# A change to a kernel

A Trainium2 kernel in raw Bass. Each change is traced through the code before it is run; then its result is given, and at the end why.

## The inputs

From the reference program:

~~~python
D_MODEL = 2048
BATCH = 1
SEQ = 256
DEPTH = 1
N_META = 16
BLOCK = 128
PAD = BLOCK - N_META
EPS = 1e-6
NEG = -1e30
FOX_HEADS = 8
FOX_HEAD_DIM = D_MODEL // 16
FOX_WIDTH = FOX_HEADS * FOX_HEAD_DIM
CONV_CH = D_MODEL // 2
CONV_K = 3
GLA_HEADS = 4
GLA_DK = D_MODEL // 16
GLA_DV = D_MODEL // 8
GLA_RANK = 16
GLA_TAU = 16.0
D_FF = D_MODEL * 11 // 4
MLP_CONV_K = 3
SPLIT_SIZES = (FOX_WIDTH, FOX_WIDTH, FOX_WIDTH, FOX_HEADS,
               CONV_CH, CONV_CH, CONV_CH,
               GLA_HEADS * GLA_DK, GLA_HEADS * GLA_DK, GLA_HEADS * GLA_DV, GLA_HEADS * GLA_DV, GLA_RANK,
               D_MODEL, D_MODEL, D_MODEL)
N_IN = sum(SPLIT_SIZES)
SPLIT_POINTS = tuple(sum(SPLIT_SIZES[:i + 1]) for i in range(len(SPLIT_SIZES) - 1))
FOX_F_START = 3 * FOX_WIDTH
kernel_name = 'hybrid_fox_shortconv_gla_block'
_drawn_inputs = setup_inputs
def setup_inputs(seed: int = 0) -> dict:
    key = jax.random.key(seed)
    ks = jax.random.split(key, 20)
    def nrm(k, shape, scale):
        return jax.random.normal(k, shape, jnp.float32) * scale
    w_in = nrm(ks[3], (DEPTH, D_MODEL, N_IN), D_MODEL ** -0.5)
    w_in = w_in.at[:, :, FOX_F_START:FOX_F_START + FOX_HEADS].multiply(0.1)
    return {
        'x': nrm(ks[0], (BATCH, SEQ, D_MODEL), 1.0),
        'meta_tokens': nrm(ks[1], (N_META, D_MODEL), 1.0),
        'norm1_g': 1.0 + nrm(ks[2], (DEPTH, D_MODEL), 0.1),
        'w_in': w_in,
        'fox_b_f': 3.0 + nrm(ks[4], (DEPTH, FOX_HEADS), 0.1),
        'gate_b': nrm(ks[5], (DEPTH, 3 * D_MODEL), 0.01),
        'conv_w': nrm(ks[6], (DEPTH, CONV_K, CONV_CH), CONV_K ** -0.5),
        'gla_w_g2': nrm(ks[7], (DEPTH, GLA_RANK, GLA_HEADS * GLA_DK), GLA_RANK ** -0.5),
        'gla_b_g': nrm(ks[8], (DEPTH, GLA_HEADS * GLA_DK), 0.1),
        'gla_norm_g': 1.0 + nrm(ks[9], (DEPTH, GLA_HEADS * GLA_DV), 0.1),
        'w_a_o': nrm(ks[10], (DEPTH, FOX_WIDTH, D_MODEL), FOX_WIDTH ** -0.5),
        'w_b_o': nrm(ks[11], (DEPTH, CONV_CH, D_MODEL), CONV_CH ** -0.5),
        'w_c_o': nrm(ks[12], (DEPTH, GLA_HEADS * GLA_DV, D_MODEL), (GLA_HEADS * GLA_DV) ** -0.5),
        'w_o': nrm(ks[13], (DEPTH, D_MODEL, D_MODEL), D_MODEL ** -0.5),
        'norm2_g': 1.0 + nrm(ks[14], (DEPTH, D_MODEL), 0.1),
        'w_up': nrm(ks[15], (DEPTH, D_MODEL, 2 * D_FF), D_MODEL ** -0.5),
        'mlp_conv_w': nrm(ks[16], (DEPTH, MLP_CONV_K, 2 * D_FF), MLP_CONV_K ** -0.5),
        'w_down': nrm(ks[17], (DEPTH, D_FF, D_MODEL), D_FF ** -0.5),
        'final_norm_g': 1.0 + nrm(ks[18], (D_MODEL,), 0.1),
    }
def setup_inputs(seed=0):
    import zlib
    import numpy as np
    out = dict(_drawn_inputs(seed))
    spreads = {}
    factors = {'fox_b_f': 50.656, 'gate_b': 24.155, 'gla_b_g': 4.522}
    for name, (base, spread) in spreads.items():
        noise = np.random.default_rng([zlib.crc32(name.encode()), seed]).standard_normal(out[name].shape)
        drawn = base * np.exp(spread * noise) if base else spread * noise
        out[name] = __import__('jax').numpy.asarray(drawn.astype(out[name].dtype))
    for name, factor in factors.items():
        out[name] = (out[name] * factor).astype(out[name].dtype)
    return out
~~~

## The kernel

This version passes the check below. Parts that the changes do not touch are left out, as marked.

~~~python
from contextlib import ExitStack
import concourse.bass as bass
from concourse import mybir
ALU = mybir.AluOpType
ACT = mybir.ActivationFunctionType
F32 = mybir.dt.float32
F32R = mybir.dt.float32r
AX_X = mybir.AxisListType.X
P = 128
EPS = 1e-6
NEG = -1e30
SLOTS = 4
# ... lines 13 to 17 left out
    def __init__(self, prev, trips, segments, double=()):
        self.trips, self.n = trips, sum(segments)
        self.parts = [2 if m in double else 1 for m in range(len(segments))]
        self.base = prev.base + prev.trips * prev.n if prev else SLOTS
# ... lines 22 to 40 left out
def hybrid_layer(nc, x, meta_tokens, norm1_g, w_in, fox_b_f, gate_b, conv_w, gla_w_g2, gla_b_g,
# ... lines 42 to 44 left out
    META = meta_tokens.shape[0]
    T = META + SEQ
    KT = D // P
    FH = fox_b_f.shape[1]
    CONV_K, CH = conv_w.shape[1:]
    FW = w_a_o.shape[1]
    RANK, GK = gla_w_g2.shape[1:]
    GH = GK // P
    GV = w_c_o.shape[1]
    DFF = w_down.shape[1]
    FT = DFF // P
    BKT = FW // P
    Q0 = META - (CONV_K - 1)
    NQ = T - Q0
    QM = META - Q0
# ... lines 60 to 82 left out
    BR = Phase(None, GH, [4] * 9, double=(3,))
# ... lines 84 to 92 left out
    NCV = CONV_K * CH // P
# ... lines 94 to 97 left out
    with ExitStack() as ctx:
        def sem(name):
            return ctx.enter_context(nc.semaphore(name))
        keep = ExitStack()
        def sb(name, shape, dt=F32, scope=None):
            return (scope or keep).enter_context(nc.sbuf_tensor(name, shape, dt))
        ps = ctx.enter_context(nc.psum_tensor("ps", [P, 8, 512], F32))
        AUX = [ps[:, 4 + b, :] for b in range(4)]
# ... lines 106 to 111 left out
        hT = sb("hT", [P, KT, T])
        par = sb("par", [P, 2 * KT + 3 * KT + 8 + GH])
        cvw = sb("cvw", [P, CONV_K, CH // P])
# ... lines 115 to 121 stand in the diff
        newt = sb("newt", [P, T])
        rinv = newt
        rstd = sb("rstd", [P, T])
# ... lines 125 to 129 left out
        bf = sb("bf", [FH, 1])
# ... lines 131 to 144 left out
        fmin = sb("fmin", [FH, T], F32, pro)
        flog = sb("flog", [FH, T], F32, pro)
# ... lines 147 to 152 left out
        br_out = ExitStack()
        bo_h = sb("bo_h", [P, 3, BKT, NQ], F32R, br_out)
        bo_l = sb("bo_l", [P, 3, BKT, NQ], F32R, br_out)
# ... lines 156 to 165 stand in the diff
        fv = sb("fv", [P, 2, T], F32, brt)
        fk = sb("fk", [P, 2, T], F32, brt)
# ... lines 168 to 174 stand in the diff
        psum_row = sb("psum_row", [P, 2, 3], F32, brt)
        pinv = sb("pinv", [P, 2, 3], F32, brt)
        gates = ExitStack()
# ... lines 178 to 184 stand in the diff
        kdtok0 = sb("kdtok0", [META, P], F32, brt)
        gvt = sb("gvt", [P, 2, DV], F32, brt)
        gvt0 = sb("gvt0", [META, DV], F32, brt)
        att = sb("att", [P, T], F32, brt)
        state = sb("state", [P, 2, DV], F32, brt)
        cc, ch = fv[:, :, 0:NC], fk[:, :, 0:NC]
# ... lines 191 to 195 left out
        ql = sb("ql", [P, LV, T], F32, early)
        kl = sb("kl", [P, LV, T], F32, early)
        lprod = kl[:].rearrange("p l t -> p (l t)")[:, 0:NA + NB]
# ... lines 199 to 206 stand in the diff
        brt.close()
        gtt = ExitStack()
        mix_h = sb("mix_h", [P, KT, NQ], F32R, gtt)
# ... lines 210 to 224 left out
        NG = D // DCOLS
# ... lines 226 to 243 left out
        const_set, mask_step = sem("const_set"), sem("mask_step")
# ... lines 245 to 252 left out
        z_ps, z_abs, z_min, z_exp, z_log, f_log = (sem(n) for n in ("z_ps", "z_abs", "z_min", "z_exp", "z_log", "f_log"))
        gate_ready = sem("gate_ready")
        b_ready = sem("b_ready")
        c_ready, ctok_ps, ctok_copied = sem("c_ready"), sem("ctok_ps"), sem("ctok_copied")
# ... lines 257 to 259 left out
        kd_ready, off_ready, tri_ready, qe_ready = sem("kd_ready"), sem("off_ready"), sem("tri_ready"), sem("qe_ready")
        kd_ps, kdtok_ready, gv_ps, gvt_ready = sem("kd_ps"), sem("kdtok_ready"), sem("gv_ps"), sem("gvt_ready")
        off_ps, tri_ps, st0_ps, st1_ps = sem("off_ps"), sem("tri_ps"), sem("st0_ps"), sem("st1_ps")
# ... lines 263 to 269 stand in the diff
        h2_hi, h2_lo, h2_squared, h2sq_sum = (sem(n) for n in ("h2_hi", "h2_lo", "h2_squared", "h2sq_sum"))
        r2_ps, r2_step, r2_inv, r2_root = sem("r2_ps"), sem("r2_step"), sem("r2_inv"), sem("r2_root")
        gate_conv, gate_silu, act_full, act_hi, act_lo = (sem(n) for n in ("gate_conv", "gate_silu", "act_full", "act_hi_ok", "act_lo_ok"))
# ... lines 273 to 294 left out
        def _(sp):
# ... lines 296 to 313 left out
            for i in range(BR.trips):
                for p_, col in enumerate((SC_C, SC_H, SC_B)):
                    branch_panels(i, p_, col)
                    if i + p_ == 0:
                        for at, src, rows in ((N2, norm2_g[0], KT),
                                              (GB, gate_b[0], 3 * KT), (GN, gla_norm_g[0], 8), (BG, gla_b_g[0], GH)):
                            sp.dma_start(prow[at:at + rows, 0, :], src.rearrange("(a b) -> a b", b=P)).then_inc(par_in, 16)
# ... lines 321 to 326 left out
                for q in range(4):
                    sp.wait_ge(lo_ready, BR.before(i, 12 + q))
# ... lines 329 to 348 left out
            for i in range(DN.trips):
                for q in range(DN.n):
# ... lines 351 to 357 left out
                    if i == 0 and q == SLOTS:
                        sp.wait_ge(set_free[1], DN_SET[1])
                        sp.dma_start(gf[:].rearrange("p g n -> p (g n)"), final_norm_g.partition_broadcast(P)).then_inc(gf_in, 16)
            for n, (g, b) in enumerate(((0, 0), (1, 0), (NG - 1, 0), (0, 1), (NG - 1, 1))):
# ... lines 362 to 365 left out
        def _(pool):
            nc.gpsimd.memset(ident[:], 0.0).then_inc(const_set, 1)
            pool.wait_ge(const_set, 1)
            nc.gpsimd.affine_select(out=ident[:], in_=ident[:], compare_op=ALU.not_equal, fill=1.0, base=0,
                                    pattern=[[-1, P]], channel_multiplier=1).then_inc(const_set, 1)
# ... lines 371 to 384 stand in the diff
                     (blocks(blockd[:, META:T], 2, SB), P // SB, SB, SB)]
            for level, at in ((32, 0), (16, NA), (8, NA + 2 * P)):
                right = blocks(lmask[:, at:at + 2 * P], 2, 2 * level)[:, :, :, level:]
# ... lines 388 to 390 left out
            for n, (view, count, step, keys) in enumerate(masks):
# ... lines 392 to 394 left out
                nc.gpsimd.affine_select(out=view, in_=view, compare_op=ALU.is_ge, fill=0.0, base=0,
                                        pattern=[[0, chunks_], [-step, count], [0, width]], channel_multiplier=1).then_inc(mask_step, 1)
                pool.wait_ge(mask_step, 3 * n + 2)
                nc.gpsimd.affine_select(out=view, in_=view, compare_op=ALU.is_ge, fill=0.0, base=keys - 1,
                                        pattern=[[0, chunks_], [step, count], [0, width]], channel_multiplier=-1).then_inc(mask_step, 1)
            pool.wait_ge(narrow_zero, 2)
            pool.wait_ge(landed[2], 16)
            nc.gpsimd.dma_start(nw[:, :, 0:FH], wi[:, FOX_F:FOX_F + FH].rearrange("(k p) n -> p k n", p=P)).then_inc(narrow_in, 16)
            nc.gpsimd.dma_start(nw[:, :, FH:FH + RANK],
                                wi[:, GLA_LR:GLA_LR + RANK].rearrange("(k p) n -> p k n", p=P)).then_inc(narrow_in, 16)
            for j in range(4):
                nc.gpsimd.dma_start(wg2[NWC * j + FH:NWC * j + FH + RANK, :], gla_w_g2[0]).then_inc(wg2_in, 16)
# ... lines 407 to 412 stand in the diff
                nc.gpsimd.tensor_tensor(ybuf[:, g], ybuf[:, g], gf[:, g].unsqueeze(1).broadcast_to([P, 2, DCOLS]),
                                        ALU.mult).then_inc(y_gained, 1)
        @block.scalar
        def _(act):
            def round_panel(ph, i, q):
# ... lines 418 to 420 left out
                nc.scalar.copy(hi[:, s, :], raw[:, s, :]).then_inc(hi_ready, 1)
# ... lines 422 to 424 left out
            act.wait_ge(const_set, 3)
            nc.scalar.activation(warm[:], ones[:, 0:1], ACT.Sqrt)
            act.wait_ge(g1_ps, 1)
            nc.scalar.copy(g1[:], ps[:, 2, 0:KT]).then_inc(g1_ok, 1)
# ... lines 429 to 452 left out
            def first_branch(q):
# ... lines 454 to 465 left out
                if q == 7:
                    act.wait_ge(small_in, 16)
                    act.wait_ge(z_min, 1)
# ... lines 469 to 473 left out
                    ins.then_inc(z_abs, 1)
                if q == 8:
                    act.wait_ge(f_abs, 1)
                    nc.scalar.activation(flog[:], flog[:], ACT.Exp, scale=-1.0)
                    act.wait_ge(z_abs, 1)
                    nc.scalar.activation(lall[:], lall[:], ACT.Exp, scale=-1.0).then_inc(z_exp, 1)
                if q == 9:
                    act.wait_ge(z_exp, 1)
                    nc.scalar.activation(flog[:], flog[:], ACT.Ln, bias=ones[0:FH, 0:1]).then_inc(f_log, 1)
                    nc.scalar.activation(lall[:], lall[:], ACT.Ln, bias=ones[:, 0:1]).then_inc(z_log, 1)
            def mixers(i, q):
# ... lines 485 to 501 left out
                if q == 8:
                    act.wait_ge(kd_ps, i + 1)
                    nc.scalar.copy(kdtok0[:], AUX[0][0:META, 0:P])
                    nc.scalar.copy(kdtok[:], AUX[0][:, P:2 * P]).then_inc(kdtok_ready, 1)
                if q == 11:
                    act.wait_ge(gv_ps, i + 1)
                    nc.scalar.copy(gvt[:].rearrange("p c v -> p (c v)"), AUX[2][:, 0:2 * DV])
                    nc.scalar.copy(gvt0[:], AUX[3][0:META, 0:DV]).then_inc(gvt_ready, 1)
                if q == 13:
                    act.wait_ge(st0_ps, i + 1)
                    nc.scalar.copy(state[:, 0, :], AUX[3][:, 0:DV]).then_inc(st0_ready, 1)
                if q == 15:
                    act.wait_ge(go_ps, i + 1)
                    nc.scalar.activation(osq[:], ps[:, 5:8:2, Q0:T], ACT.Square)
                    for e in range(2):
                        ins = nc.scalar.activation(on[:, e, :], AUX[1 + 2 * e][:, Q0:T], ACT.Copy,
                                                   scale=par[:, bass.ds(i * 2 + (GN + e), 1)])
                    ins.then_inc(go_copied, 1)
                if q == 17:
                    act.wait_ge(vt_ps, i + 1)
                    nc.scalar.copy(vtok[:].rearrange("p c h d -> p (c h d)"), AUX[2])
                    nc.scalar.copy(vtok0[:].rearrange("p h d -> p (h d)"), AUX[1][0:META, 0:2 * P]).then_inc(vtok_ready, 1)
# ... lines 524 to 533 stand in the diff
                    for rows, a, b, t in ((P, 0, T, 0), (P, T, T + META + P, 1), (QM, T + META + P, 432, 2)):
                        ins = nc.scalar.activation(sc[0:rows, h, a:b], sc[0:rows, h, a:b], ACT.Exp,
                                                   bias=nmax[0:rows, h, t:t + 1], accum_out=psum_row[0:rows, h, t:t + 1])
                    ins.then_inc(p_exp, 1)
# ... lines 538 to 555 stand in the diff
                    if i + q > 0:
                        round_panel(BR, i, q + LOOK)
                    if i == 0 and q < SCQ:
# ... lines 559 to 563 left out
                    if q == SCQ - 1:
                        act.wait_ge(ob_full, i + 1)
                        nc.scalar.copy(bo_h[:, 1, bass.ds(i * 2, 2), :], cy).then_inc(ob_hi, 1)
            def gate_trip(i, first):
                for q in range(GT.n):
# ... lines 569 to 580 left out
                    if q == GT.n - 1:
                        act.wait_ge(mix_full, i + 1)
                        nc.scalar.copy(mix_h[:, bass.ds(i * 2, 2), :], mixf[:]).then_inc(mix_hi, 1)
# ... lines 584 to 586 left out
            with act.Fori(0, WO.trips) as i:
                for q in range(WO.n):
                    round_panel(WO, i, q + LOOK)
                    if q % 4 == 3:
                        pair = q // 4
                        act.wait_ge(set_free[pair], i + (WO_SET[pair] + 1))
                        nc.scalar.activation(osqm[:], hT[:, bass.ds(i * 4 + 2 * pair, 2), Q0:T], ACT.Square).then_inc(h2_squared, 1)
# ... lines 594 to 598 left out
            def up_trip(i, first):
                for q in range(UP.n):
# ... lines 601 to 607 left out
                    if q == UP.n - 1:
                        act.wait_ge(act_full, i + 1)
                        nc.scalar.copy(act_h[:, bass.ds(i * 2, 2), :], yu[:]).then_inc(act_hi, 1)
# ... lines 611 to 656 left out
        def _(dve):
            chain = [0, 0, 0]
            def link(ins):
                chain[2] += 1
                ins.then_inc(vec, 1)
            def linked(i):
                dve.wait_ge(vec, i * chain[1] + (chain[0] + chain[2]))
# ... lines 664 to 672 left out
            def split_panel(ph, i, q):
                s = ph.slot(q)
                dve.wait_ge(hi_ready, ph.panel(i, q) + 1)
                nc.vector.tensor_tensor(lo[:, s, :], raw[:, s, :], hi[:, s, :].bitcast(F32),
                                        ALU.subtract).then_inc(lo_ready, 1)
            def pair_done(ph, i, q):
                dve.wait_ge(panel_used, ph.panel(i, q) + 1)
            def root_step(i, n):
                link(nc.vector.tensor_tensor(newt[:, 0:n], rstd[:, 0:n], rstd[:, 0:n], ALU.mult))
                linked(i)
                link(nc.vector.scalar_tensor_tensor(out=newt[:, 0:n], in0=newt[:, 0:n], scalar=-0.5, in1=var[:, 0:n],
                                                    op0=ALU.mult, op1=ALU.mult))
                linked(i)
                link(nc.vector.scalar_tensor_tensor(out=rstd[:, 0:n], in0=newt[:, 0:n], scalar=1.5, in1=rstd[:, 0:n],
                                                    op0=ALU.add, op1=ALU.mult))
                linked(i)
            def evacuate(dst, ph, i, q, st, n, a=0):
# ... lines 690 to 696 stand in the diff
            nc.vector.tensor_reduce(fsel[:], ident[:].rearrange("p (j r) -> p r j", r=NWC)[:, 0:FH, :], AX_X, ALU.add).then_inc(sel_ready, 1)
            nc.vector.tensor_reduce(msel[:], ident[:].rearrange("p (c m) -> p m c", m=META), AX_X, ALU.add).then_inc(sel_ready, 1)
            nc.vector.memset(sst[:], 1.0)
            nc.vector.memset(psum_row[:], 1.0)
            nc.vector.memset(gqk[:, 0, 0:Q0], 0.0)
            link(nc.vector.memset(every[:], 0.0))
            linked(0)
            link(nc.vector.memset(subs(every[:])[:, :, 0:1], 1.0))
# ... lines 705 to 722 left out
            def first_branch(q):
# ... lines 724 to 751 left out
                if q == 6:
# ... lines 753 to 759 left out
                    ins.then_inc(z_min, 1)
                if q == 10:
                    dve.wait_ge(z_min, 1)
                    dve.wait_ge(f_log, 1)
                    nc.vector.tensor_tensor_scan(crow[:], fmin[:], flog[:], 0.0, ALU.add, ALU.subtract).then_inc(c_ready, 1)
                    dve.wait_ge(z_log, 1)
                    for g in range(GH):
                        for a, b in ((0, META), (META, META + P), (META + P, T)):
                            ins = nc.vector.tensor_tensor_scan(ball[:, g, a:b], zall[:, g, a:b], lall[:, g, a:b], 0.0, ALU.add, ALU.subtract)
                        ins.then_inc(b_ready, 1)
                if q == SCQ - 1:
                    dve.wait_ge(mask_step, 21)
                    dve.wait_ge(c_ready, 1)
                    dve.wait_ge(b_ready, GH)
            def mixers(i, q):
# ... lines 775 to 791 stand in the diff
                                                      ALU.subtract)
                    if q == 2:
                        ins.then_inc(tri_sub, 1)
                if q == 3:
                    for n, level in enumerate(LEVELS):
                        a = 0 if level == META // 2 else META
                        own = bh[:, a:T].rearrange("p (i t) -> p i t", t=2 * level)
                        nc.vector.tensor_tensor(ql[:, n, a:T].rearrange("p (i t) -> p i t", t=2 * level), own,
                                                own[:, :, level - 1:level].broadcast_to([P, (T - a) // (2 * level), 2 * level]),
                                                ALU.subtract)
                    nc.vector.tensor_scalar(kd[:, 0:META], bh[:, 0:META], bh[:, META - 1:META], None, ALU.subtract)
                    nc.vector.tensor_scalar(kd[:, META:META + P], bh[:, META:META + P], bh[:, META + P - 1:META + P], None,
                                            ALU.subtract).then_inc(off_sub, 1)
                if q == 5:
# ... lines 806 to 820 left out
                    nc.vector.tensor_tensor(qe[:], gqk[:, 0, :], eb[:], ALU.mult).then_inc(qe_ready, 1)
# ... lines 822 to 847 left out
                if q == 13:
# ... lines 849 to 852 left out
                    nc.vector.tensor_tensor(att[:, META:T], att[:, META:T], lprod[:, 0:2 * P], ALU.add).then_inc(att_ready, 1)
                    dve.wait_ge(st0_ready, i + 1)
                    dve.wait_ge(st1_ps, i + 1)
                    nc.vector.scalar_tensor_tensor(out=state[:, 1, :], in0=state[:, 0, :], scalar=eb[:, META + P - 1:META + P],
                                                   in1=AUX[2][:, 0:DV], op0=ALU.mult, op1=ALU.add).then_inc(st1_ready, 1)
                if q == 16:
                    dve.wait_ge(go_copied, i + 1)
                    nc.vector.tensor_tensor(osq[:, 0, :], osq[:, 0, :], osq[:, 1, :], ALU.add).then_inc(gsq_sum, 1)
                if q == 18:
                    dve.wait_ge(gstat_ps, i + 1)
                    link(nc.vector.tensor_scalar(var[:, 0:NQ], AUX[0][:, 0:NQ], 1.0 / DV, EPS, ALU.mult, ALU.add))
                    linked(0)
                    nc.vector.reciprocal(rinv[:, 0:NQ], var[:, 0:NQ]).then_inc(gstat_inv, 1)
                if q == 20:
# ... lines 867 to 869 left out
                    link(nc.vector.tensor_tensor(on, on, rstd[:, 0:NQ].unsqueeze(1).broadcast_to([P, 2, NQ]), ALU.mult))
                if q in (21, 22):
# ... lines 872 to 888 stand in the diff
                    ins.then_inc(smax_ready, 1)
                if q == 24:
                    for h in range(2):
                        dve.wait_ge(p_exp, i * 2 + (h + 1))
                        link(nc.vector.reciprocal(pinv[:, h, :], psum_row[:, h, :]))
                        linked(0)
                        for rows, a, b, t in ((P, 0, T, 0), (P, T, T + META + P, 1), (QM, T + META + P, 432, 2)):
                            ins = nc.vector.tensor_scalar(sc[0:rows, h, a:b], sc[0:rows, h, a:b], pinv[0:rows, h, t:t + 1],
                                                          None, ALU.mult)
                        ins.then_inc(p_ready, 1)
# ... lines 899 to 912 left out
                if q == 30:
                    dve.wait_ge(oa_hi, i + 1)
                    nc.vector.tensor_tensor(bo_l[:, 0, bass.ds(i * 2, 2), :], ps[:, 5:8:2, Q0:T],
                                            bo_h[:, 0, bass.ds(i * 2, 2), :].bitcast(F32), ALU.subtract).then_inc(oa_lo, 1)
# ... lines 917 to 929 left out
            def conv_branch(i, q):
# ... lines 931 to 953 left out
                if q == SCQ - 1:
# ... lines 955 to 957 left out
                    nc.vector.tensor_tensor(bo_l[:, 1, bass.ds(i * 2, 2), :], cy,
                                            bo_h[:, 1, bass.ds(i * 2, 2), :].bitcast(F32), ALU.subtract).then_inc(bo_lo, 1)
# ... lines 960 to 972 left out
            def gate_trip(i, first):
                if not first:
                    trip(1)
                for q in range(GT.n):
# ... lines 977 to 995 left out
                    if q == 17:
# ... lines 997 to 999 left out
                        nc.vector.tensor_tensor(mixf[:], mixf[:], mixt[:], ALU.add).then_inc(mix_full, 1)
                        dve.wait_ge(mix_hi, i + 1)
                        nc.vector.tensor_tensor(mix_l[:, bass.ds(i * 2, 2), :], mixf[:],
                                                mix_h[:, bass.ds(i * 2, 2), :].bitcast(F32), ALU.subtract).then_inc(mix_lo, 1)
# ... lines 1004 to 1011 left out
            with dve.Fori(0, WO.trips) as i:
                for q in range(WO.n):
                    split_panel(WO, i, q + LOOK)
                    if q % 4 == 3:
                        pair = q // 4
                        at = bass.ds(i * 4 + 2 * pair, 2)
                        pair_done(WO, i, q)
                        nc.vector.tensor_tensor(hT[:, at, Q0:T], hT[:, at, Q0:T], pset(pair, NQ), ALU.add).then_inc(set_free[pair], 1)
                        dve.wait_ge(h2_squared, i * 2 + (pair + 1))
                        for n in range(2):
                            nc.vector.tensor_tensor(sqsum[:, 0:NQ], sqsum[:, 0:NQ], osqm[:, n, :], ALU.add).then_inc(h2sq_sum, 1)
# ... lines 1023 to 1030 left out
            def up_trip(i, first):
                trip(5)
                for q in range(UP.n):
                    split_panel(UP, i, q + LOOK)
                    if first and q == 1:
                        dve.wait_ge(r2_ps, 1)
                        nc.vector.tensor_scalar(var[:, 0:NQ], AUX[0][:, 0:NQ], 1.0 / D, EPS, ALU.mult, ALU.add).then_inc(r2_step, 1)
                        dve.wait_ge(r2_step, 1)
                        nc.vector.reciprocal(rinv[:, 0:NQ], var[:, 0:NQ]).then_inc(r2_inv, 1)
                    if first and q == 2:
# ... lines 1041 to 1046 left out
                        nc.vector.scalar_tensor_tensor(out=rstd[:, 0:NQ], in0=newt[:, 0:NQ], scalar=1.5, in1=rstd[:, 0:NQ],
                                                       op0=ALU.add, op1=ALU.mult).then_inc(r2_step, 1)
# ... lines 1049 to 1069 left out
                    if q == UP.n - 1:
# ... lines 1071 to 1073 left out
                        nc.vector.tensor_tensor(act_l[:, bass.ds(i * 2, 2), :], yu[:],
                                                act_h[:, bass.ds(i * 2, 2), :].bitcast(F32), ALU.subtract).then_inc(act_lo, 1)
# ... lines 1076 to 1079 left out
            def down_trip(i):
                for q in range(DN.n):
                    if not (i == DN.trips - 1 and q + LOOK >= DN.n):
                        split_panel(DN, i, q + LOOK)
                    if q % DQ == DQ - 1:
# ... lines 1085 to 1089 left out
                        for b in range(2):
                            nc.vector.tensor_tensor(ybuf[:, g, b, :], ybuf[:, g, b, :], ps[:, 2 * (g % 2) + b, :],
                                                    ALU.add).then_inc(set_free[g % 2], 1)
            for i in range(DN.trips):
                down_trip(i)
            def add_last(b):
                dve.wait_ge(last_ps, b + 1)
                part = ybuf[:, NG - 1, b, :]
                nc.vector.tensor_tensor(part, part, ps[:, 2 * ((NG - 1) % 2) + b, :], ALU.add).then_inc(last_sum, 1)
# ... lines 1099 to 1104 left out
            def refine_last(b):
# ... lines 1106 to 1111 left out
                nc.vector.scalar_tensor_tensor(out=tokst[:, 2, b:b + 1], in0=tokst[:, 3, b:b + 1], scalar=1.5,
                                               in1=tokst[:, 2, b:b + 1], op0=ALU.add, op1=ALU.mult).then_inc(fst_ready, 1)
# ... lines 1114 to 1139 left out
        def _(pe):
# ... lines 1141 to 1158 left out
            pe.wait_ge(const_set, 3)
# ... lines 1160 to 1175 left out
            nc.tensor.transpose(ps[:, 2, 0:KT], prow[0:KT, 4, :], ident[0:KT, 0:KT]).then_inc(g1_ps, 1)
# ... lines 1177 to 1186 left out
            def first_branch(q):
                if q == 4:
# ... lines 1189 to 1192 left out
                    for k in range(CONV_K):
                        at = NPAR + NCV + k * 2 * FT
# ... lines 1195 to 1215 left out
            def gla_state_parts(i, q):
                if q == 7:
                    pe.wait_ge(kd_ready, i + 1)
                    nc.tensor.transpose(AUX[0][0:META, 0:P], kd[:, 0:META], ident[:])
                    nc.tensor.transpose(AUX[0][:, P:2 * P], kd[:, META:META + P], ident[:]).then_inc(kd_ps, 1)
                if q == 8:
                    pe.wait_ge(off_ready, i + 1)
                    for n, bank, at, skip in ((1, 1, 0, 0), (0, 1, 2 * P, 64), (2, 2, 0, 0), (3, 2, 2 * P, 0)):
                        for c in range(2):
                            tok = META + c * P
                            w = P - skip
                            nc.tensor.matmul(AUX[bank][:, at + c * w:at + (c + 1) * w], kl[:, n, tok:tok + P],
                                             ql[:, n, tok + skip:tok + P], start=True, stop=True)
                    nc.tensor.matmul(AUX[1][:, 3 * P:NA], kl[:, LV - 1, 0:P], ql[:, LV - 1, 0:META], start=True,
# ... lines 1230 to 1235 stand in the diff
                            nc.tensor.transpose(AUX[2][:, c * DV + e * P:c * DV + (e + 1) * P],
                                                gv[:, e, META + c * P:META + (c + 1) * P], ident[:])
                        ins = nc.tensor.transpose(AUX[3][0:META, e * P:(e + 1) * P], gv[:, e, 0:META], ident[:])
# ... lines 1239 to 1249 left out
            def gla_output(i):
                pe.wait_ge(st1_ready, i + 1)
                pe.wait_ge(att_ready, i + 1)
                pe.wait_ge(qe_ready, i + 1)
# ... lines 1254 to 1259 left out
                        nc.tensor.matmul(o[:, tok], gvt[:, c, cols], att[:, tok], start=True, stop=False)
                        ins = nc.tensor.matmul(o[:, tok], state[:, c, cols], qe[:, tok], start=False, stop=True)
                ins.then_inc(go_ps, 1)
# ... lines 1263 to 1306 stand in the diff
                    gla_output(i)
                if q == 17:
                    pe.wait_ge(gsq_sum, i + 1)
                    nc.tensor.matmul(AUX[0][:, 0:NQ], ones[:], osq[:, 0, :], start=True, stop=True).then_inc(gstat_ps, 1)
                if q == 16:
                    pe.wait_ge(go_copied, i + 1)
                    pe.wait_ge(set_free[0], i * BR_PER[0] + (BR_SET[0] + 3))
                    for h in range(2):
                        for c in range(2):
                            nc.tensor.transpose(AUX[2][:, (2 * c + h) * P:(2 * c + h + 1) * P],
                                                fv[:, h, META + c * P:META + (c + 1) * P], ident[:])
                        ins = nc.tensor.transpose(AUX[1][0:META, h * P:(h + 1) * P], fv[:, h, 0:META], ident[:])
# ... lines 1319 to 1331 stand in the diff
                    pair = q // 4
                    st = (0, 1, 2, 0, 1, 0, 1, 0, 1)[pair]
# ... lines 1334 to 1340 left out
                    if i == 0 and q == 12:
                        pe.wait_ge(z_abs, 1)
                        pe.wait_ge(z_min, 1)
# ... lines 1344 to 1354 left out
            def gate_trip(i, first):
                for q in range(GT.n):
# ... lines 1357 to 1368 left out
                    if first and q == 12:
                        pe.wait_ge(oa_lo, BR.trips)
# ... lines 1371 to 1453 left out
~~~

## The check

Each version is built for the chip and then run in the instruction-level simulator with its race detector on. The run must end, and the outputs must be finite and agree with the reference within bounds. A version can fail by a data race, a semaphore race, a deadlock, NaN or inf, wrong values, a read of memory that it has not written, or a refusal by the build. The simulator fills memory that was never written with NaN and refuses most reads of bytes that still belong to an earlier tile.

## Change 1, to the kernel above

~~~diff
--- before.py
+++ after.py
@@ -115,7 +115,6 @@
         mcw = sb("mcw", [P, CONV_K, 2 * FT])
         N2, GB, GN, BG = KT, 2 * KT, 5 * KT, 5 * KT + 8
         NPAR = BG + GH
-        ones_r = sb("ones_r", [32 + FH, P], F32R)
         ident = sb("ident", [P, P])
         ones = sb("ones", [P, P])
         var = sb("var", [P, T])
@@ -156,10 +155,9 @@
         brt = ExitStack()
         ball = sb("ball", [P, GH, T], F32, brt)
         crow = sb("crow", [FH, T], F32, brt)
+        crow_dram = nc.dram_tensor("crow_dram", [FH, T], F32, kind="Internal").ap()
         ctok = sb("ctok", [P, 2, FH], F32, brt)
         ctok0 = sb("ctok0", [QM, FH], F32, brt)
-        causal = sb("causal", [P, P], F32, brt)
-        causal0 = sb("causal0", [QM, META], F32, brt)
         blockd = sb("blockd", [P, T], F32, brt)
         every = sb("every", [P, P + SB], F32, brt)
         lmask = sb("lmask", [P, NA + NB], F32, brt)
@@ -168,7 +166,7 @@
         fq = sb("fq", [P, 2, T], F32, brt)
         gqk = sb("gqk", [P, 2, T], F32, brt)
         gv = sb("gv", [P, 2, T], F32, brt)
-        cneg = sb("cneg", [FH, 2, T], F32, brt)
+        crep = sb("crep", [P, 2, T], F32, brt)
         vtok = sb("vtok", [P, 2, 2, P], F32, brt)
         vtok0 = sb("vtok0", [META, 2, P], F32, brt)
         nmax = sb("nmax", [P, 2, 3], F32, brt)
@@ -178,7 +176,7 @@
         bh = sb("bh", [P, T], F32, gates)
         eb = sb("eb", [P, T], F32, gates)
         gates.close()
-        cst = sb("cst", [32 + FH, 2, T], F32R, brt)
+        cmask = sb("cmask", [P, 2, 432], F32, brt)
         kd = sb("kd", [P, META + P], F32, brt)
         qe = sb("qe", [P, T], F32, brt)
         kdtok = sb("kdtok", [P, P], F32, brt)
@@ -199,8 +197,8 @@
         early.close()
         late = ExitStack()
         sc = sb("sc", [P, 2, 432], F32, late)
-        pt = sb("pt", [P, 384], F32, late)
-        pt0 = sb("pt0", [META, 2 * P + QM], F32, late)
+        pt = sb("pt", [P, 2, 384], F32, late)
+        pt0 = sb("pt0", [META, 2, NQ], F32, late)
         osq = sb("osq", [P, 2, NQ], F32, late)
         sil = osq
         late.close()
@@ -263,7 +261,7 @@
         st0_ready, st1_ready, att_ready, go_ps, go_copied = (sem(n) for n in ("st0_ready", "st1_ready", "att_ready", "go_ps", "go_copied"))
         gsq_sum = sem("gsq_sum")
         gstat_ps, gstat_inv, gstat_root = sem("gstat_ps"), sem("gstat_inv"), sem("gstat_root")
-        cneg_ready, vt_ps, vtok_ready, score_ps = sem("cneg_ready"), sem("vt_ps"), sem("vtok_ready"), sem("score_ps")
+        crow_out, crep_in, cmask_step, cmask_ready, vt_ps, vtok_ready, score_ps = sem("crow_out"), sem("crep_in"), sem("cmask_step"), sem("cmask_ready"), sem("vt_ps"), sem("vtok_ready"), sem("score_ps")
         smax_ready, p_exp, p_ready, pt_ps, pt_copied, pv_ps = (sem(n) for n in ("smax_ready", "p_exp", "p_ready", "pt_ps", "pt_copied", "pv_ps"))
         r_neg, r_exp, oc_full, oc_hi, oa_hi, oa_lo, ob_full, ob_hi, bo_lo = (sem(n) for n in ("r_neg", "r_exp", "oc_full", "oc_hi", "oa_hi", "oa_lo", "ob_full", "ob_hi", "bo_lo"))
         mix_full, mix_hi, mix_lo = sem("mix_full"), sem("mix_hi"), sem("mix_lo")
@@ -371,14 +369,8 @@
             nc.gpsimd.memset(ones[:], 1.0).then_inc(const_set, 1)
             nc.gpsimd.memset(nw[:], 0.0).then_inc(narrow_zero, 1)
             nc.gpsimd.memset(wg2[:], 0.0).then_inc(narrow_zero, 1)
-            nc.gpsimd.memset(causal[:], 0.0).then_inc(const_set, 1)
-            nc.gpsimd.memset(causal0[:], 0.0).then_inc(const_set, 1)
             nc.gpsimd.memset(lmask[:], 0.0).then_inc(const_set, 1)
-            pool.wait_ge(const_set, 6)
-            nc.gpsimd.affine_select(out=causal0[:], in_=causal0[:], compare_op=ALU.is_ge, fill=NEG, base=Q0,
-                                    pattern=[[-1, META]], channel_multiplier=1)
-            nc.gpsimd.affine_select(out=causal[:], in_=causal[:], compare_op=ALU.is_ge, fill=NEG, base=0,
-                                    pattern=[[-1, P]], channel_multiplier=1)
+            pool.wait_ge(const_set, 4)
             def blocks(row, c, width):
                 return row.rearrange("p (c i t) -> p c i t", c=c, t=width)
             masks = [(blocks(blockd[:, 0:META], 1, SB), META // SB, SB, SB),
@@ -407,6 +399,31 @@
             pool.wait_ge(narrow_in, 32)
             pool.wait_ge(g1_ok, 1)
             nc.gpsimd.tensor_tensor(nws[:], nw[:], g1[:].unsqueeze(2).broadcast_to([P, KT, NWC]), ALU.mult).then_inc(narrow_ok, 1)
+            pool.wait_ge(c_ready, 1)
+            nc.gpsimd.dma_start(crow_dram, crow[:]).then_inc(crow_out, 16)
+            pool.wait_ge(crow_out, 16)
+            pool.wait_ge(ctok_copied, 1)
+            for i in range(BR.trips):
+                if i > 0:
+                    pool.wait_ge(cmask_ready, i)
+                    pool.wait_ge(smax_ready, 2 * i)
+                for h in range(2):
+                    nc.gpsimd.dma_start(crep[:, h, :], crow_dram[2 * i + h].partition_broadcast(P)).then_inc(crep_in, 16)
+                pool.wait_ge(crep_in, 32 * (i + 1))
+                pool.wait_ge(qe_ready, i + 1)
+                parts = ((P, 0, T, ctok[:, 1, :]), (P, T, META + P, ctok[:, 0, :]), (QM, T + META + P, META, ctok0[:]))
+                for h in range(2):
+                    for rows, at, keys, own in parts:
+                        ins = nc.gpsimd.tensor_scalar(cmask[0:rows, h, at:at + keys], crep[0:rows, h, 0:keys], -1.0,
+                                                      own[0:rows, 2 * i + h:2 * i + h + 1], ALU.mult, ALU.add)
+                ins.then_inc(cmask_step, 1)
+                pool.wait_ge(cmask_step, i + 1)
+                for h in range(2):
+                    for rows, at, keys, base in ((P, META + P, P, 0), (P, T + META, P, 0), (QM, T + META + P, META, Q0)):
+                        part = cmask[0:rows, h, at:at + keys]
+                        ins = nc.gpsimd.affine_select(out=part, in_=part, compare_op=ALU.is_ge, fill=NEG, base=base,
+                                                      pattern=[[-1, keys]], channel_multiplier=1)
+                ins.then_inc(cmask_ready, 1)
             pool.wait_ge(gf_in, 16)
             for g in range(NG - 1):
                 pool.wait_ge(y_squared, 2 * g + 2)
@@ -524,10 +541,10 @@
                 if q == 19:
                     act.wait_ge(gstat_inv, i + 1)
                     nc.scalar.activation(rstd[:, 0:NQ], rinv[:, 0:NQ], ACT.Sqrt).then_inc(gstat_root, 1)
-                if q == 21:
-                    act.wait_ge(ctok_ps, i + 1)
-                    nc.scalar.copy(ctok[:].rearrange("p b h -> p (b h)"), AUX[2][:, 0:2 * FH])
-                    nc.scalar.copy(ctok0[:], AUX[2][0:QM, 2 * FH:3 * FH]).then_inc(ctok_copied, 1)
+                if i == 0 and q == 5:
+                    act.wait_ge(ctok_ps, 1)
+                    nc.scalar.copy(ctok[:].rearrange("p b h -> p (b h)"), AUX[3][:, 0:2 * FH])
+                    nc.scalar.copy(ctok0[:], AUX[3][0:QM, 2 * FH:3 * FH]).then_inc(ctok_copied, 1)
                 if q in (22, 23):
                     h = q - 22
                     act.wait_ge(smax_ready, i * 2 + (h + 1))
@@ -538,18 +555,17 @@
                 if q == 25:
                     act.wait_ge(r_neg, i + 1)
                     nc.scalar.activation(sil[:], sil[:], ACT.Exp).then_inc(r_exp, 1)
-                if q in (26, 28):
-                    h = (q - 26) // 2
-                    act.wait_ge(pt_ps, i * 2 + (h + 1))
-                    if h:
-                        act.wait_ge(pv_ps, i * 2 + 1)
-                    nc.scalar.copy(pt[:], AUX[0][:, 0:384])
-                    nc.scalar.copy(pt0[:], AUX[2][0:META, 0:2 * P + QM]).then_inc(pt_copied, 1)
                 if q == 27:
+                    act.wait_ge(pt_ps, i + 1)
+                    for h in range(2):
+                        nc.scalar.copy(pt[:, h, :], AUX[h][:, 0:384])
+                        ins = nc.scalar.copy(pt0[:, h, :], AUX[2 + h][0:META, 0:NQ])
+                    ins.then_inc(pt_copied, 1)
+                if q == 28:
                     act.wait_ge(oc_full, i + 1)
                     nc.scalar.copy(bo_h[:, 2, bass.ds(i * 2, 2), :], sil[:]).then_inc(oc_hi, 1)
                 if q == 30:
-                    act.wait_ge(pv_ps, i * 2 + 2)
+                    act.wait_ge(pv_ps, i + 1)
                     nc.scalar.copy(bo_h[:, 0, bass.ds(i * 2, 2), :], ps[:, 5:8:2, Q0:T]).then_inc(oa_hi, 1)
             for i in range(BR.trips):
                 for q in range(BR.n):
@@ -690,7 +706,6 @@
                 pair_done(ph, i, q)
                 r = rs1[:, a:a + n].unsqueeze(1).broadcast_to([P, 2, n])
                 nc.vector.tensor_tensor(dst, pset(st, n), r, ALU.mult).then_inc(set_free[st], 1)
-            nc.vector.memset(ones_r[:].bitcast(F32), 1.0)
             dve.sem_inc(lo_ready, SLOTS)
             trip(0)
             dve.wait_ge(const_set, 2)
@@ -775,17 +790,6 @@
                 bs, q16, k16 = subs(bh[:]), subs(gqk[:, 0, :]), subs(gqk[:, 1, :])
                 if q == 0:
                     dve.wait_ge(bh_ready, i + 1)
-                if q == 14:
-                    dve.wait_ge(st1_ready, i + 1)
-                    link(nc.vector.memset(cst[:].bitcast(F32), 0.0))
-                    for h in range(2):
-                        ins = nc.vector.tensor_scalar(cneg[:, h, :], crow[:], ident[0:FH, bass.ds(i * 2 + h, 1)], -1.0,
-                                                      ALU.mult, ALU.mult)
-                    link(ins)
-                    linked(0)
-                    link(nc.vector.tensor_copy(cst[0:FH], cneg[:]))
-                    linked(0)
-                    nc.vector.tensor_tensor(cst[32:32 + FH], cneg[:], cst[0:FH].bitcast(F32), ALU.subtract).then_inc(cneg_ready, 1)
                 if q < 3:
                     for r in ((0, 1), (2, 3, 4), (5, 6, 7))[q]:
                         ins = nc.vector.tensor_tensor(tri_r(r), bs[:, :, r:SB], bs[:, :, r:r + 1].broadcast_to([P, NSB, SB - r]),
@@ -872,17 +876,10 @@
                     h = q - 21
                     S = AUX[1 + 2 * h]
                     dve.wait_ge(score_ps, i * 2 + (h + 1))
-                    dve.wait_ge(ctok_copied, i + 1)
-                    c1, c2 = ctok[:, 0, bass.ds(i * 2 + h, 1)], ctok[:, 1, bass.ds(i * 2 + h, 1)]
-                    nc.vector.scalar_tensor_tensor(out=sc[:, h, META + P:T], in0=S[:, META + P:T], scalar=c2, in1=causal[:],
-                                                   op0=ALU.add, op1=ALU.add)
-                    nc.vector.tensor_scalar(sc[:, h, 0:META + P], S[:, 0:META + P], c2, None, ALU.add)
-                    nc.vector.scalar_tensor_tensor(out=sc[:, h, T + META:T + META + P], in0=S[:, T + META:T + META + P], scalar=c1,
-                                                   in1=causal[:], op0=ALU.add, op1=ALU.add)
-                    nc.vector.tensor_scalar(sc[:, h, T:T + META], S[:, T:T + META], c1, None, ALU.add)
-                    link(nc.vector.scalar_tensor_tensor(out=sc[0:QM, h, T + META + P:432], in0=S[0:QM, T + META + P:432],
-                                                        scalar=ctok0[:, bass.ds(i * 2 + h, 1)], in1=causal0[:],
-                                                        op0=ALU.add, op1=ALU.add))
+                    dve.wait_ge(cmask_ready, i + 1)
+                    nc.vector.tensor_tensor(sc[:, h, 0:T + META + P], S[:, 0:T + META + P], cmask[:, h, 0:T + META + P], ALU.add)
+                    link(nc.vector.tensor_tensor(sc[0:QM, h, T + META + P:432], S[0:QM, T + META + P:432],
+                                                 cmask[0:QM, h, T + META + P:432], ALU.add))
                     linked(0)
                     for rows, a, b, t in ((P, 0, T, 0), (P, T, T + META + P, 1), (QM, T + META + P, 432, 2)):
                         ins = nc.vector.tensor_reduce(nmax[0:rows, h, t:t + 1], sc[0:rows, h, a:b], AX_X, ALU.max, negate=True)
@@ -1230,6 +1227,7 @@
                                      stop=True).then_inc(off_ps, 1)
                 if q == 10:
                     pe.wait_ge(off_masked, i + 1)
+                    pe.wait_ge(ctok_copied, 1)
                     pe.wait_ge(set_free[1], i * BR_PER[1] + (BR_SET[1] + 2))
                     for e in range(2):
                         for c in range(2):
@@ -1263,44 +1261,38 @@
             def fox_scores(i):
                 pe.wait_ge(set_free[0], i * BR_PER[0] + (BR_SET[0] + 4))
                 pe.wait_ge(set_free[1], i * BR_PER[1] + (BR_SET[1] + 3))
-                pe.wait_ge(cneg_ready, i + 1)
                 pe.wait_ge(vtok_ready, i + 1)
                 for h in range(2):
                     S = AUX[1 + 2 * h]
-                    for at, q_at, keys in ((0, META + P, T), (T, META, META + P)):
-                        nc.tensor.matmul(S[:, at:at + keys], fq[:, h, q_at:q_at + P], fk[:, h, 0:keys], start=True, stop=False)
-                        nc.tensor.matmul(S[:, at:at + keys], ones_r[:], cst[:, h, 0:keys], start=False, stop=True)
-                    at = T + META + P
-                    nc.tensor.matmul(S[:, at:at + META], ones_r[:], cst[:, h, 0:META], start=True, stop=False)
-                    nc.tensor.matmul(S[:, at:at + META], fq[:, h, Q0:Q0 + P], fk[:, h, 0:META], start=False,
+                    nc.tensor.matmul(S[:, 0:T], fq[:, h, META + P:T], fk[:, h, 0:T], start=True, stop=True)
+                    nc.tensor.matmul(S[:, T:T + META + P], fq[:, h, META:META + P], fk[:, h, 0:META + P], start=True, stop=True)
+                    nc.tensor.matmul(S[0:QM, T + META + P:432], fq[:, h, Q0:META], fk[:, h, 0:META], start=True,
                                      stop=True).then_inc(score_ps, 1)
+            def fox_rows():
+                pe.wait_ge(c_ready, 1)
+                pe.wait_ge(z_abs, 1)
+                pe.wait_ge(z_min, 1)
                 for c in range(2):
-                    nc.tensor.transpose(AUX[2][:, c * FH:(c + 1) * FH], crow[:, META + c * P:META + (c + 1) * P],
-                                        ident[0:FH, 0:FH])
-                nc.tensor.transpose(AUX[2][0:QM, 2 * FH:3 * FH], crow[:, Q0:META], ident[0:FH, 0:FH]).then_inc(ctok_ps, 1)
-            def fox_transposes(i, h):
-                pe.wait_ge(p_ready, i * 2 + (h + 1))
-                if h == 0:
-                    pe.wait_ge(ctok_copied, i + 1)
-                else:
-                    pe.wait_ge(pt_copied, i * 2 + 1)
-                t1 = T
-                nc.tensor.transpose(AUX[0][:, 0:P], sc[:, h, META + P:T], ident[:])
-                nc.tensor.transpose(AUX[0][:, P:2 * P], sc[:, h, META:META + P], ident[:])
-                nc.tensor.transpose(AUX[0][:, 2 * P:3 * P], sc[:, h, t1 + META:t1 + META + P], ident[:])
-                nc.tensor.transpose(AUX[2][0:META, 0:P], sc[:, h, 0:META], ident[:])
-                nc.tensor.transpose(AUX[2][0:META, P:2 * P], sc[:, h, t1:t1 + META], ident[:])
-                nc.tensor.transpose(AUX[2][0:META, 2 * P:2 * P + QM], sc[0:QM, h, t1 + META + P:t1 + 2 * META + P],
-                                    ident[0:QM, 0:QM]).then_inc(pt_ps, 1)
-            def fox_output(i, h):
-                pe.wait_ge(pt_copied, i * 2 + (h + 1))
-                o = AUX[1 + 2 * h]
-                nc.tensor.matmul(o[:, META + P:T], vtok[:, 1, h, :], pt[:, 0:P], start=True, stop=False)
-                nc.tensor.matmul(o[:, META + P:T], vtok[:, 0, h, :], pt[:, P:2 * P], start=False, stop=False)
-                nc.tensor.matmul(o[:, META + P:T], vtok0[:, h, :], pt0[:, 0:P], start=False, stop=True)
-                nc.tensor.matmul(o[:, META:META + P], vtok[:, 0, h, :], pt[:, 2 * P:3 * P], start=True, stop=False)
-                nc.tensor.matmul(o[:, META:META + P], vtok0[:, h, :], pt0[:, P:2 * P], start=False, stop=True)
-                nc.tensor.matmul(o[:, Q0:META], vtok0[:, h, :], pt0[:, 2 * P:2 * P + QM], start=True, stop=True).then_inc(pv_ps, 1)
+                    nc.tensor.transpose(AUX[3][:, c * FH:(c + 1) * FH], crow[:, META + c * P:META + (c + 1) * P], ident[0:FH, 0:FH])
+                nc.tensor.transpose(AUX[3][0:QM, 2 * FH:3 * FH], crow[:, Q0:META], ident[0:FH, 0:FH]).then_inc(ctok_ps, 1)
+            def fox_transposes(i):
+                pe.wait_ge(p_ready, i * 2 + 2)
+                for h in range(2):
+                    for n, at in enumerate((T + META, META, META + P)):
+                        nc.tensor.transpose(AUX[h][:, n * P:(n + 1) * P], sc[:, h, at:at + P], ident[:])
+                for h in range(2):
+                    nc.tensor.transpose(AUX[2 + h][0:META, QM:QM + P], sc[:, h, T:T + META], ident[:])
+                    nc.tensor.transpose(AUX[2 + h][0:META, QM + P:NQ], sc[:, h, 0:META], ident[:])
+                    ins = nc.tensor.transpose(AUX[2 + h][0:META, 0:QM], sc[0:QM, h, T + META + P:432], ident[0:QM, 0:QM])
+                ins.then_inc(pt_ps, 1)
+            def fox_output(i):
+                pe.wait_ge(pt_copied, i + 1)
+                for h in range(2):
+                    o = AUX[1 + 2 * h]
+                    nc.tensor.matmul(o[:, Q0:T], vtok0[:, h, :], pt0[:, h, :], start=True, stop=False)
+                    nc.tensor.matmul(o[:, META:T], vtok[:, 0, h, :], pt[:, h, 0:2 * P], start=False, stop=False)
+                    ins = nc.tensor.matmul(o[:, META + P:T], vtok[:, 1, h, :], pt[:, h, 2 * P:3 * P], start=False, stop=True)
+                ins.then_inc(pv_ps, 1)
             def mixers(i, q):
                 gla_state_parts(i, q)
                 if q == 14:
@@ -1319,13 +1311,12 @@
                     ins.then_inc(vt_ps, 1)
                 if q == 20:
                     fox_scores(i)
-                if q == 25:
-                    fox_transposes(i, 0)
-                if q == 27:
-                    fox_transposes(i, 1)
-                    fox_output(i, 0)
+                if q == 26:
+                    fox_transposes(i)
                 if q == 29:
-                    fox_output(i, 1)
+                    fox_output(i)
+                if i == 0 and q == 4:
+                    fox_rows()
             window = [(C0, NC), (C0, NC), (Q0, NQ)] + [(0, T)] * 4 + [(Q0, NQ)] * 2
             for i in range(BR.trips):
                 for q in range(BR.n):
~~~

### Trace

1. Hunks in the diff's order.
- `ones_r` goes; `causal` and `causal0` go; the DRAM scratch `crow_dram` [FH, T] comes.
- `cneg` becomes `crep` [P, 2, T]. `cst` [40, 2, T] becomes `cmask` [P, 2, 432], allocated right after `gates.close()`.
- `pt` and `pt0` gain a head axis in `late`.
- Semaphores: `cneg_ready` goes; `crow_out`, `crep_in`, `cmask_step` and `cmask_ready` come.
- Pool: two memsets and two selects go, so its wait falls from 6 to 4. A new per-trip loop builds `cmask` by DMA, `tensor_scalar` and `affine_select`.
- ACT: the `ctok` copy moves to trip 0, q 5, from AUX[3]. The `pt` copies merge at q 27, and `oc_hi` moves to q 28.
- DVE: the `ones_r` memset and the q 14 block (with its `st1_ready` wait) go. Score sums read `cmask`.
- PE: `ctok_copied` is waited at q 10. Scores lose the `ones_r` matmuls. `fox_rows` comes, and transposes and outputs merge.

2. `const_set` count. Pool increments once each for the ident memset, the ident select, the ones memset and the lmask memset: 4. `pool.wait_ge(const_set, 4)` is reachable and is the full total. The other printed waits are for 2 and 3, and the first three increments keep their place. Closed.

3. `crow_dram`. `crow` is written by the DVE scan that increments `c_ready`; Pool waits for 1, issues the DMA, and waits `crow_out` 16 before any read of `crow_dram`. The Trainium skill's DMA page asks for exactly that full-increment wait between a DMA that writes bytes and one that reads them. `crep_in` gains 2 x 16 per trip and the waits are 32, 64, 96, 128: full totals each time. Closed.

4. `crep` reuse. For i = 1 Pool waits `cmask_ready` 1, incremented by the last select, which follows `cmask_step` 1, itself on the last `tensor_scalar`. Do the earlier five `tensor_scalar` instructions finish before that? Each Pool core takes its own 16 partitions in order and all operands are on the same partitions, so the last one's completion covers them. Closed.

5. Cmask values. T = 272, META = 16, P = 128, QM = 2, Q0 = 14. Part 0 covers columns 0:272 with ctok chunk 1 (second query block); part 1 covers 272:416 with chunk 0; part 2 covers 416:432 on 2 rows. The causal regions 144:272, 288:416 and 416:432 match the old ones: base 0, 0 and Q0. The key term is -crow, as the old `cneg` gave. The arithmetic is right.

6. Merged output. `pt0` columns 0:2 hold meta queries, 2:130 the first block and 130:258 the second, so `o[:, Q0:T]` matches NQ = 258. `pt[:, h, 0:256]` holds queries 1 and 2 against keys 1, transposed from sc at 288 and 16, and goes with `vtok[:, 0]`; columns 256:384 come from sc at 144 and go with `vtok[:, 1]`. One start=True over the whole window in bank AUX[1+2h] opens the group, and later matmuls add. AUX[1] and AUX[3] were read by ACT before `pt_copied`, and PE waits for i + 1. Closed.

7. `ctok` in AUX[3]. PE writes it at mixers q 4 of trip 0 after `z_abs` and `z_min`; the next printed write of AUX[3] is at q 10, behind the new `ctok_copied` wait. ACT copies at q 5, one step after PE. No cycle is visible.

8. Which bytes does `cmask` occupy? The lines are `bh = sb("bh", [P, T], F32, gates)`, `eb = sb("eb", [P, T], F32, gates)`, `gates.close()`, then `cmask`. Closing `gates` frees 1088 + 1088 = 2176 bytes, and the next allocation lands on them. The old `cst` was 2 x 272 x 4 = 2176 bytes, exactly on top. The new `cmask` is 3456 bytes: with offset 0 at the start of `bh`, `eb` spans 1088 to 2176. Head 0 of `cmask` spans 0 to 1728, head 1 spans 1728 to 3456. So `cmask` covers `bh` and `eb` entirely.

9. When are `bh` and `eb` last read, and what does Pool wait for? Pool waits `pool.wait_ge(qe_ready, i + 1)`. That increment sits on DVE's q 5 multiply, `qe = gqk * eb`. Later, at q 13, DVE executes `scalar_tensor_tensor(out=state[:, 1, :], in0=state[:, 0, :], scalar=eb[:, META + P - 1:META + P], ...)`, which increments `st1_ready`. The element is eb[143], at byte 1088 + 572 = 1660. In `cmask` that is head 0, element 415: the last column of part 1, 272:416, written by the `tensor_scalar` with `ctok[:, 0, :]` and again by the select on 288:416.

10. Does anything order this write after that read? For trip 0 Pool's waits are `c_ready` 1, `crow_out` 16, `ctok_copied` 1 (ACT, q 5), `crep_in` 32 and `qe_ready` 1. None is raised by an instruction after q 5. DVE's q 13 read waits `st0_ready` and `st1_ps`, neither of which Pool raises. For trip 1 Pool adds `cmask_ready` 1 and `smax_ready` 2, both of trip 0, then `qe_ready` 2; the read of trip 1 is again uncovered. The last trip is the same. The removed q 14 block began with `dve.wait_ge(st1_ready, i + 1)` before touching `cst`: that was the guard for these bytes, and it went with the block. DVE's `cmask_ready` wait at q 21 comes after the read and orders only the consumer. This stays open and is a race in each trip.

11. Remaining places. `cmask` of trip i - 1 is read by DVE before that trip's `smax_ready`, and Pool's overwrite in trip i waits 2i: fine. The next trip's write of `bh` against DVE's read of `cmask` rests on left-out lines. `crep` may overlie prologue buffers, whose last readers are partly left out too. Space: ones_r -512, masks about -576, cmask +1280 in the permanent or branch scope; `late` grows by about 2.5 KiB, and the total cannot be formed. Operands on Pool are all SBUF, with [P, 1] scalars, which is legal.

12. Weighing. The values, counts and PSUM groups hold. The unguarded write by Pool over `eb[143]` against DVE's q 13 read is unordered on any schedule, so a race detector should flag it. If the write lands first, the GLA state is also scaled by a mask value (NEG or a score bias), but the race is expected to be reported first. Forecast: a data race on the bytes shared by `cmask` and `eb`.

Verdict before the run: it fails with a data race (chance of passing: 5 in 100).

### Result

The version failed with a data race.

~~~text
RaceCondition: Single-core race (core 0)
READ(eb) without proper synchronization with prior op WRITE(cmask) which is Pool instruction #44, but this READ is only synchronized with Pool instructions through #39.
Prior Instruction I-953 :  PL TensorScalarPtr out=[dt.float32@cmask_set+272:[[864, 128], [1, 144]]] in=[dt.float32@crep_set:[[544, 128], [1, 144]], -1, dt.float32@ctok_set:[[16, 128], [1, 1]]] op0=AluOpType.mult reverse0=False op1=AluOpType.add reverse1=False apply_transpose=False is_tensor_scalar_addr=False is_scalar_tensor_tensor=False is_tensor_tensor_scan=False negate_second_output=False 
Current Instruction I-2860 : DVE TensorScalarPtr wait:S[st1_ps]>=1 out=[dt.float32@state_set+256:[[512, 128], [1, 256]]] in=[dt.float32@state_set:[[512, 128], [1, 256]], dt.float32@eb_set+143:[[272, 128], [1, 1]], dt.float32@ps_set+3072:[[4096, 128], [1, 256]]] op0=AluOpType.mult reverse0=False op1=AluOpType.add reverse1=False apply_transpose=False is_tensor_scalar_addr=False is_scalar_tensor_tensor=True is_tensor_tensor_scan=False negate_second_output=False  update:S[st1_ready]++1
~~~

## Trying a fix

Steps 8 to 10 found this fault: Pool #44 is the `tensor_scalar` over `cmask` columns 272:416, `eb[143]` is its column 415, and the DVE read is the q 13 update of `state`. Pool must wait for that read's `st1_ready`, which also implies `qe_ready`.

~~~diff
--- before.py
+++ after.py
@@ -411,5 +411,5 @@
                     nc.gpsimd.dma_start(crep[:, h, :], crow_dram[2 * i + h].partition_broadcast(P)).then_inc(crep_in, 16)
                 pool.wait_ge(crep_in, 32 * (i + 1))
-                pool.wait_ge(qe_ready, i + 1)
+                pool.wait_ge(st1_ready, i + 1)
                 parts = ((P, 0, T, ctok[:, 1, :]), (P, T, META + P, ctok[:, 0, :]), (QM, T + META + P, META, ctok0[:]))
                 for h in range(2):
~~~

Each trip's mask writes now follow the last printed read of `eb`. No cycle shows: `st1_ready` needs nothing from that trip's mask, and its next increment follows `cmask_ready`, so the count is exact. No bytes move. What remains is whether the next `bh` write follows the mask reads, how the wider `late` scope and `crep` overlay other buffers, and bank ownership in left-out lines; a second hidden race is possible but less likely than a pass. Chance of passing: 75 in 100.

The patched version passed the check.

The pass confirms that `st1_ready` is the order the reported pair lacked; the patched version was not run on a chip. The patch cures the fault, because Pool now waits for the reading instruction's own increment. It gives up only the overlap of mask building with DVE's work between q 5 and q 13 of a trip. The forecast's doubts about left-out lines were stated as doubts. No other printed place needs mending.

## Why change 1 failed

The deciding rule comes from the Trainium skill's architecture page: engines run in parallel, and unsynchronised access to one memory is a real hazard. In the passing kernel `cst` held the start of this place, and DVE wrote it only after `dve.wait_ge(st1_ready, i + 1)` at q 14. That guard left with the block. A chip could compute `state` from a mask value; not run.

The trace in hindsight. The forecast before the run was right, and steps 8 to 10 decided it.

Step 2 is false in "The other printed waits are for 2 and 3": Pool also prints `pool.wait_ge(const_set, 1)`. That wait follows the first increment, which keeps its place, so the step's conclusion stands.

Step 4 is incomplete. The operands of each instruction start at the same partition, but the last `tensor_scalar` covers QM = 2 rows and the first ones of each head cover 128. Its conclusion holds, because each core takes the instructions in order and the Trainium skill's GPSIMD page says an instruction completes only when all eight cores are done, idle ones signalling too.

Step 7 rested in part on left-out lines, as did step 11's doubts about the next trip's `bh` write, `crep`'s overlay and the space total. The pass of the patched version answers the ordering doubts among these for the simulator only.

To carry over. When a buffer placed over freed ones changes its writing engine, its size or its guard, list every late reader of the freed buffers, down to single-column scalar operands, and check that the new writer is ordered after each of them, by a wait or an explicit drain of its own or through a chain of waits.
